# A change to a kernel

A Trainium2 kernel in Tile. Each change is traced through the code before it is run; then its result is given, and at the end why.

## The inputs

From the reference program:

~~~python
D_MODEL = 1024
BATCH = 1
SEQ = 256
DEPTH = 2
D_MIX = D_MODEL
D_RG = D_MIX // 2
RG_BLOCKS = 8
RG_BLOCK_W = D_RG // RG_BLOCKS
CONV_W = 4
RG_C = 8.0
GLA_HEADS = 4
GLA_VD = D_MIX - D_RG
GLA_KD = GLA_VD // 2
GLA_DK = GLA_KD // GLA_HEADS
GLA_DV = GLA_VD // GLA_HEADS
GLA_RANK = 16
GLA_TAU = 16.0
GLA_CHUNK = 64
D_IN = 2 * D_RG + 2 * GLA_KD + 2 * GLA_VD + GLA_RANK
D_FF = 2816
N_EXPERTS = 8
TOP_K = 2
N_DENSE = (DEPTH + 1) // 2
N_MOE = DEPTH // 2
EPS = 1e-6
kernel_name = "hybrid_rglru_gla_moe_adaln_trunk"
_drawn_inputs = setup_inputs
def setup_inputs(seed: int = 0) -> dict:
    key = jax.random.key(seed)
    ks = jax.random.split(key, 32)
    def nrm(k, shape, scale):
        return scale * jax.random.normal(k, shape, jnp.float32)
    a0 = jax.random.uniform(ks[13], (DEPTH, D_RG), jnp.float32, 0.9, 0.999)
    a_root = a0 ** (1.0 / RG_C)
    rg_lambda = jnp.log(a_root) - jnp.log1p(-a_root)
    return {
        "x": nrm(ks[0], (BATCH, SEQ, D_MODEL), 1.0),
        "c": nrm(ks[1], (BATCH, D_MODEL), 1.0),
        "ada_w": nrm(ks[2], (DEPTH, D_MODEL, 6 * D_MODEL), 0.5 * D_MODEL ** -0.5),
        "ada_b": nrm(ks[3], (DEPTH, 6 * D_MODEL), 0.01),
        "norm_mix_g": 1.0 + nrm(ks[4], (DEPTH, D_MODEL), 0.05),
        "norm_ffn_g": 1.0 + nrm(ks[5], (DEPTH, D_MODEL), 0.05),
        "w_in": nrm(ks[6], (DEPTH, D_MODEL, D_IN), D_MODEL ** -0.5),
        "rg_conv_w": nrm(ks[7], (DEPTH, CONV_W, D_RG), CONV_W ** -0.5),
        "rg_conv_b": nrm(ks[8], (DEPTH, D_RG), 0.01),
        "rg_wa": nrm(ks[9], (DEPTH, RG_BLOCKS, RG_BLOCK_W, RG_BLOCK_W), RG_BLOCK_W ** -0.5),
        "rg_ba": nrm(ks[10], (DEPTH, D_RG), 0.01),
        "rg_wx": nrm(ks[11], (DEPTH, RG_BLOCKS, RG_BLOCK_W, RG_BLOCK_W), RG_BLOCK_W ** -0.5),
        "rg_bx": nrm(ks[12], (DEPTH, D_RG), 0.01),
        "rg_lambda": rg_lambda,
        "gla_wg2": nrm(ks[14], (DEPTH, GLA_RANK, GLA_KD), GLA_RANK ** -0.5),
        "gla_bg": nrm(ks[15], (DEPTH, GLA_KD), 0.1),
        "gla_norm_g": 1.0 + nrm(ks[16], (DEPTH, GLA_DV), 0.05),
        "w_out": nrm(ks[17], (DEPTH, D_MIX, D_MODEL), D_MIX ** -0.5),
        "ffn_w1": nrm(ks[18], (N_DENSE, D_MODEL, D_FF), D_MODEL ** -0.5),
        "ffn_w3": nrm(ks[19], (N_DENSE, D_MODEL, D_FF), D_MODEL ** -0.5),
        "ffn_w2": nrm(ks[20], (N_DENSE, D_FF, D_MODEL), D_FF ** -0.5),
        "router_w": nrm(ks[21], (N_MOE, D_MODEL, N_EXPERTS), D_MODEL ** -0.5),
        "moe_w1": nrm(ks[22], (N_MOE, N_EXPERTS, D_MODEL, D_FF), D_MODEL ** -0.5),
        "moe_w3": nrm(ks[23], (N_MOE, N_EXPERTS, D_MODEL, D_FF), D_MODEL ** -0.5),
        "moe_w2": nrm(ks[24], (N_MOE, N_EXPERTS, D_FF, D_MODEL), D_FF ** -0.5),
        "final_g": 1.0 + nrm(ks[25], (D_MODEL,), 0.05),
    }
def setup_inputs(seed=0):
    import zlib
    import numpy as np
    out = dict(_drawn_inputs(seed))
    spreads = {}
    factors = {'rg_conv_b': 4.403, 'rg_ba': 64.0, 'rg_bx': 44.518, 'gla_bg': 3.915, 'gla_norm_g': 3.926}
    for name, (base, spread) in spreads.items():
        noise = np.random.default_rng([zlib.crc32(name.encode()), seed]).standard_normal(out[name].shape)
        drawn = base * np.exp(spread * noise) if base else spread * noise
        out[name] = __import__('jax').numpy.asarray(drawn.astype(out[name].dtype))
    for name, factor in factors.items():
        out[name] = (out[name] * factor).astype(out[name].dtype)
    return out
~~~

## The kernel

This version passes the check below. Parts that the changes do not touch are left out, as marked.

~~~python
from contextlib import ExitStack
import concourse.bass as bass
import concourse.tile as tile
from concourse import mybir
from concourse._compat import with_exitstack
from concourse.masks import make_identity
F32 = mybir.dt.float32
F32R = mybir.dt.float32r
BF16 = mybir.dt.bfloat16
I32 = mybir.dt.int32
AF = mybir.ActivationFunctionType
ALU = mybir.AluOpType
AX = mybir.AxisListType
PSUM = bass.MemoryType.PSUM
P = 128
H = 64
SEQ, D, DEPTH = 256, 1024, 2
NT = SEQ // P
KD = D // P
DFF = 2816
KF = DFF // P
NE = 8
# ... lines 23 to 30 stand in the diff
X_AT = 0
# ... lines 32 to 40 stand in the diff
    off = 0
    for name, n in (
        ("nmg", 16), ("nfg", 16), ("cT", 8), ("convw", 32), ("convb", 8), ("ba", 8),
        ("bx", 8), ("lam", 8), ("bg", 4), ("glag", 2), ("rw", 64), ("ab", 96),
    ):
        _COLS[name] = (off, n)
        off += n
    return off
NCOLS = _plan_cols()
@with_exitstack
def trunk(
    ctx: ExitStack,
# ... lines 53 to 63 left out
    f1: bass.AP,
    f3: bass.AP,
    f2: bass.AP,
    m1: bass.AP,
    m3: bass.AP,
    m2: bass.AP,
    fg: bass.AP,
    out: bass.AP,
):
    nc = tc.nc
    pe, dve, act, pool = nc.tensor, nc.vector, nc.scalar, nc.gpsimd
# ... lines 75 to 82 stand in the diff
    banks = [front.enter_context(tc.tile_pool(name="psa", bufs=4, space=PSUM))]
    uid = [0]
    def nm(s):
        uid[0] += 1
        return f"{s}{uid[0]}"
    def pa():
        return banks[0].tile([P, 512], F32, tag="a", name=nm("pa"))
    def pb():
        return psb.tile([P, 512], F32, tag="b", name=nm("pb"))
    def pm():
        return psm.tile([P, 512], F32, tag="m", name=nm("pm"))
    def const(shape, dt, name, pl=cst):
        return pl.tile(shape, dt, tag=name, name=name)
    BANKS = (pm, pm, pa, pa)
    pools = [rawp]
    once = []
    last_load = []
    def slot():
        if once:
            pl = once.pop(0)
        else:
            pl = pools.pop(0)
            pools.append(pl)
        if callable(pl):
            return pl()
        return pl.tile([P, 2048], F32, tag="raw", name=nm("raw"))
    def load(ap):
        t = slot()
        last_load[:] = [nc.sync.dma_start(t[:], ap)]
        return t
    def split(src, n=1024):
        hi = splp.tile([P, 1024], F32R, tag="whi", name=nm("whi"))
        lo = splp.tile([P, 1024], F32R, tag="wlo", name=nm("wlo"))
        with ExitStack() as order:
            if holds:
                for i in holds.pop(0):
                    order.enter_context(tc.issue_after(i.ins))
            act.activation(hi[:, :n], src, AF.Copy)
            dve.tensor_tensor(lo[:, :n], src, hi[:, :n].bitcast(F32), op=ALU.subtract)
        return hi, lo
    holds = []
    def hold(*plan):
        holds[:] = [behind for n, *behind in plan for _ in range(n)]
    def mm3(ps, l_hi, l_lo, r_hi, r_lo, first, last):
        pe.matmul(ps, l_hi, r_hi, start=first, stop=False)
        pe.matmul(ps, l_hi, r_lo, start=False, stop=False)
        return pe.matmul(ps, l_lo, r_hi, start=False, stop=last)
    cv = const([P, NCOLS], F32, "cv")
    act.dma_start(cv[:], cols)
    xs = const([P, NT, D], F32, "xs")
# ... lines 133 to 143 left out
    cs = const([P, KD], F32, "cs")
    act.activation(cs[:], col("cT", 0, 8), AF.Silu)
    cact = const([P, KD, 32], F32, "cact", pre)
    dve.tensor_copy(cact[:], cs[:].unsqueeze(2).to_broadcast([P, KD, 32]))
# ... lines 148 to 175 left out
    pool.affine_select(cmf[:], cmf[:], pattern=[[1, P]], compare_op=ALU.is_ge, fill=0.0,
                       base=0, channel_multiplier=-1)
# ... lines 178 to 180 left out
    def transpose(o, i):
        return pe.transpose(o, i, ident[:i.shape[0], :i.shape[0]])
    gate_m = const([P, D], F32, "gate_m", pre)
    gate_f = const([P, D], F32, "gate_f")
# ... lines 185 to 188 left out
    def ada(layer, kind, on_dve=True, bank=pb):
        n = ("sh_m", "sc_m", "gt_m", "sh_f", "sc_f", "gt_f").index(kind)
        is_gate = kind[:2] == "gt"
        acc = pre.tile([P, D], F32, tag="acc", name=nm("acc"))
# ... lines 193 to 200 left out
        if not on_dve:
            ps = bank()
# ... lines 203 to 217 left out
        if is_gate:
# ... lines 219 to 221 left out
            dst = gate_m if kind == "gt_m" else gate_f
# ... lines 223 to 229 left out
        else:
            r = P
            if on_dve:
                r = 64
                ps = pm()
# ... lines 235 to 239 left out
            tp = pm()
            for b in range(4):
                transpose(tp[:, b * P:b * P + r], row[:r, b * P:(b + 1) * P])
            tv = tp[:].rearrange("p (b i h c) -> p c i h b", i=2, h=2, c=32)[:, 0]
# ... lines 244 to 256 left out
        queue.extend([g, 4] for g in slices)
    def left():
        return sum(n for _, n in queue)
# ... lines 260 to 262 left out
        for _ in range(n):
# ... lines 264 to 283 left out
    def norm(kind, layer, h_hi, h_lo, alone=False):
        turned = []
# ... lines 286 to 299 left out
        def modulate():
            a, b = mod["sc_" + kind, layer], mod["sh_" + kind, layer]
            marks = []
            for j in range(4):
                tv = turned[j][:].rearrange("p (k t) -> p k t", k=2)
                h = pre.tile([P, 2, SEQ], F32, tag="h32", name=nm("h32"), bufs=2)
                for kk in range(2):
                    k = 2 * j + kk
                    ai = act.activation(h[:, kk, :], tv[:, kk, :], AF.Identity, bias=b[:, k:k + 1],
                                        scale=a[:, k:k + 1])
                o = slice(2 * j, 2 * j + 2)
                dve.tensor_copy(h_hi[:, o, :], h[:])
                di = dve.tensor_tensor(h_lo[:, o, :], h[:], h_hi[:, o, :].bitcast(F32), op=ALU.subtract)
# ... lines 313 to 322 left out
    def stationary_pair(ps, unit, h_hi, h_lo):
        parts = [split(unit[:, 0:1024]), split(unit[:, 1024:2048])]
        pv = ps.rearrange("p (b t) -> p b t", b=2)
        for b in range(2):
            for k in range(KD):
                hi, lo = parts[k // 4]
# ... lines 329 to 334 left out
    def residual(units, l_hi, l_lo, gate, block, n_fill=0, keep=0):
        acc = [[pb(), pb()], [pa(), pa()]]
        n = 2 * len(units)
        def add(k0, parts, t, c):
            for i, (hi, lo) in enumerate(parts):
                k = k0 + i
                last = mm3(acc[t][c][:], l_hi[:, k, t * P:(t + 1) * P], l_lo[:, k, t * P:(t + 1) * P],
                           hi[:, c * 512:(c + 1) * 512], lo[:, c * 512:(c + 1) * 512], k == 0, k == n - 1)
            return last
# ... lines 344 to 353 left out
        parts = parts_of(len(units) - 2) + parts_of(len(units) - 1)
# ... lines 355 to 363 left out
    def mixer(layer, fills, h_hi, h_lo, after_norm, next_block):
        with (tc.tile_pool(name=f"mix{layer}", bufs=1) as mp,
              tc.tile_pool(name=f"mid{layer}", bufs=1, side="right", reuse_waits="tile") as md):
# ... lines 367 to 465 left out
            tp = pm()
            tv = tp[:].rearrange("p (t b c) -> p t b c", t=2, b=2)
# ... lines 468 to 486 left out
            def natural(u0, dst, func):
                ps = [pa(), pa()]
                for i in range(2):
                    w = load_fill(win[layer, u0 + i], fills[u0 + i])
                    for j in range(2):
                        hi, lo = split(w[:, j * 1024:(j + 1) * 1024])
# ... lines 493 to 501 left out
            vg = cst.tile([P, NT, D], F32, tag="xn", name=nm("vg"))
# ... lines 503 to 521 left out
            for i in range(2):
                ps = pa()
# ... lines 524 to 560 left out
            for b in range(2):
                tp = pm()
                tv = tp[:].rearrange("p (h t) -> p h t", h=2)
# ... lines 564 to 572 left out
    def dense(layer, per_unit, h_hi, h_lo, next_block):
        fill(AT_DENSE)
        with tc.tile_pool(name="ffn", bufs=1) as fp:
            a_hi = fp.tile([P, KF, SEQ], F32R, tag="a_hi", name="a_hi")
            a_lo = fp.tile([P, KF, SEQ], F32R, tag="a_lo", name="a_lo")
            for u in range(11):
                p1, p3 = pa(), pa()
# ... lines 580 to 588 left out
            last = residual([f2[i] for i in range(11)], a_hi, a_lo, gate_f, next_block(), n_fill=1, keep=LATE_ADA)
# ... lines 590 to 592 left out
    def router_set():
        layer = DEPTH - 1
        A, B = mod["sc_f", layer], mod["sh_f", layer]
# ... lines 596 to 605 left out
    def router_block():
        rwa, lb = ready["rwa"], ready["lb"]
        l = const([P, NT, NE], F32, "l")
        xT = cst.tile([P, KD, SEQ], F32, tag="xn", name="xT")
# ... lines 610 to 612 left out
        def block(t, c):
# ... lines 614 to 617 left out
            tp = pm()
            tv = tp[:].rearrange("p (k s) -> p k s", k=4)
# ... lines 620 to 634 left out
    def experts():
        A, B = mod["sc_f", DEPTH - 1], mod["sh_f", DEPTH - 1]
        l, rss = ready["l"], ready["rss"]
        front.close()
        banks[:] = [ctx.enter_context(tc.tile_pool(name=n, bufs=b, space=PSUM, reuse_waits="tile"))
                    for n, b in (("psi", 3), ("pso", 1))]
        ep = ctx.enter_context(tc.tile_pool(name="moe", bufs=1, reuse_waits="tile"))
        def et(shape, name, dt=F32, bufs=1):
            return ep.tile(shape, dt, tag=name, name=nm(name), bufs=bufs)
        more = ctx.enter_context(tc.tile_pool(name="more", bufs=MORE, side="right", reuse_waits="tile"))
        first = ctx.enter_context(ExitStack())
        ahead = first.enter_context(tc.tile_pool(name="ahead", bufs=AHEAD, side="right", reuse_waits="tile"))
        once.extend([ahead] * AHEAD + [more] * MORE + [rawp] * RAW_BUFS)
        once.append(lambda: cst.tile([P, 2048], F32, tag="xn", name=nm("raw")))
        once.append(lambda: et([P, 2048], "big"))
        pools[:] = [more] * MORE + [rawp] * RAW_BUFS
        t_hi, t_lo = et([P, NT, D], "t_hi", F32R), et([P, NT, D], "t_lo", F32R)
        tri8 = et([P, NE, NE], "tri8")
        pool.memset(tri8[:], 1.0)
        pool.affine_select(tri8[:], tri8[:], pattern=[[1, NE], [-1, NE]], compare_op=ALU.is_gt, fill=0.0,
                           base=0, channel_multiplier=0)
        gt_, eq_ = et([P, NT, NE, NE], "gt_"), et([P, NT, NE, NE], "eq_")
        le = l[:].unsqueeze(3).to_broadcast([P, NT, NE, NE])
        lj = l[:].unsqueeze(2).to_broadcast([P, NT, NE, NE])
        dve.tensor_tensor(eq_[:], lj, le, op=ALU.is_equal)
        dve.tensor_tensor(eq_[:], eq_[:], tri8[:].unsqueeze(1).to_broadcast([P, NT, NE, NE]), op=ALU.mult)
        dve.tensor_tensor(gt_[:], lj, le, op=ALU.is_gt)
        dve.tensor_tensor(gt_[:], gt_[:], eq_[:], op=ALU.add)
        rank = et([P, NT, NE], "rank")
        dve.tensor_reduce(rank[:], gt_[:], axis=AX.X, op=ALU.add)
        sel = et([P, NT, NE], "sel")
        dve.tensor_scalar(sel[:], rank[:], 2.0, None, op0=ALU.is_lt)
        selb = et([P, NT, NE], "selb", BF16)
        dve.tensor_copy(selb[:], sel[:])
        mx = et([P, NT], "mx")
        dve.tensor_reduce(mx[:], l[:], axis=AX.X, op=ALU.max)
        gates = et([P, NT, NE], "gates")
        dve.tensor_tensor(gates[:], l[:], mx[:].unsqueeze(2).to_broadcast([P, NT, NE]), op=ALU.subtract)
        expd = act.activation(gates[:], gates[:], AF.Exp)
        dve.tensor_tensor(gates[:], gates[:], sel[:], op=ALU.mult)
        den = et([P, NT], "den")
        dve.tensor_reduce(den[:], gates[:], axis=AX.X, op=ALU.add)
        dve.reciprocal(den[:], den[:])
        dve.tensor_tensor(gates[:], gates[:], den[:].unsqueeze(2).to_broadcast([P, NT, NE]), op=ALU.mult)
        tri, oneb = et([P, P], "tri", BF16), et([P, P], "oneb", BF16)
        pool.memset(tri[:], 1.0)
        pool.affine_select(tri[:], tri[:], pattern=[[1, P]], compare_op=ALU.is_gt, fill=0.0,
                           base=0, channel_multiplier=-1)
        pool.memset(oneb[:], 1.0)
        pp = pm()
# ... lines 685 to 688 left out
        pos = et([P, NT, NE], "pos")
        dve.scalar_tensor_tensor(pos[:], pv, 1.0, sel[:], op0=ALU.add, op1=ALU.mult)
        iota_i = et([P, 2, P], "h32", I32, bufs=2)[:, 0, :]
        pool.iota(iota_i, pattern=[[1, P]], base=1, channel_multiplier=0)
        iota = et([P, P], "iota")
        dve.tensor_copy(iota[:], iota_i)
        def turned(oh, dt):
            tp = pm()
            tv = tp[:, :SEQ].rearrange("p (t s) -> p t s", t=NT)
            for t in range(NT):
                transpose(tv[:, t, :], oh[:, t, :].bitcast(F32))
            o = et([P, NT, P], "oht", dt, bufs=4)
            act.activation(o[:], tv, AF.Copy)
            return o
        idx_i = et([P, NE], "idx_i", I32)
# ... lines 704 to 712 stand in the diff
            o = et([P, NE], name)
            m, eq = placed["m"], placed["eq"]
            dve.tensor_tensor(eq[:], m[:], src.unsqueeze(1).to_broadcast(sq), op=ALU.mult)
            dve.tensor_reduce(o[:], eq[:], axis=AX.X, op=ALU.add)
            return o
        def place():
            cnt_ps = pm()
            for t in range(NT):
                pe.matmul(cnt_ps[:, :NE], oneb[:], selb[:, t, :], start=(t == 0), stop=(t == NT - 1))
            cnt, key = et([P, NE], "cnt"), et([P, NE], "key")
            act.activation(cnt[:], cnt_ps[:, :NE], AF.Copy)
            pool.tensor_scalar(key[:], cnt[:], float(NE), None, op0=ALU.mult)
            pool.tensor_tensor(key[:], key[:], idx[:], op=ALU.subtract)
            pool.memset(key[:, 0:1], 2.0 * SEQ * NE)
            kj, ke = key[:].unsqueeze(1).to_broadcast(sq), key[:].unsqueeze(2).to_broadcast(sq)
            m, eq = (ep.tile(sq, F32, tag=n_, name=nm(n_)) for n_ in ("pm_", "pe_"))
            def summed(v):
                for n_ in (4, 2, 1):
                    pool.tensor_tensor(v[:, :, :n_], v[:, :, :n_], v[:, :, n_:2 * n_], op=ALU.add)
                return v[:, :, 0]
            pool.tensor_tensor(m[:], kj, ke, op=ALU.subtract)
            pool.tensor_scalar(m[:], m[:], 0.0, 1.0, op0=ALU.max, op1=ALU.min)
            rank = summed(m)
            pool.tensor_tensor(eq[:], rank.unsqueeze(1).to_broadcast(sq), idx[:].unsqueeze(2).to_broadcast(sq),
                               op=ALU.subtract)
            pool.tensor_tensor(eq[:], eq[:], eq[:], op=ALU.mult)
            pool.tensor_scalar(eq[:], eq[:], 1.0, -1.0, op0=ALU.min, op1=ALU.mult)
            pool.tensor_scalar(m[:], eq[:], 1.0, None, op0=ALU.add)
            pool.tensor_tensor(eq[:], m[:], idx[:].unsqueeze(1).to_broadcast(sq), op=ALU.mult)
            number_i = et([P, NE], "number_i", I32)
            pool.tensor_copy(number_i[:], summed(eq))
            placed.update(m=m, eq=eq, cnt=cnt, number=number_i)
        def place_rest():
            for name, src in (("pos", pos), ("gates", gates)):
                placed[name] = [by_place(src[:, t, :], f"{name}_p{t}") for t in range(NT)]
            over_f = by_place(placed["cnt"][:], "over_f")
            dve.tensor_tensor(over_f[:], over_f[:], cap[:], op=ALU.is_gt)
            over = et([P, NE + 1], "over", I32)
            dve.tensor_copy(over[:, :NE], over_f[:])
            most = et([P, 1], "most")
            dve.tensor_reduce(most[:], over_f[:], axis=AX.X, op=ALU.max)
            dve.tensor_copy(over[:, NE:], most[:])
            past = et([P, NT, NE], "past")
            for t in range(NT):
                dve.tensor_tensor(past[:, t, :], placed["pos"][t][:], cap[:], op=ALU.subtract)
            placed.update(past=past, over=over)
        def of_place(w_, p, u):
            if p and p not in ids:
                with tc.issue_after(last_load[0].ins):
                    ids[p] = nc.values_load(placed["number"][0:1, p:p + 1], engines=(mybir.EngineType.SP,),
                                            min_val=0, max_val=NE - 1)
# ... lines 764 to 792 stand in the diff
                    dve.tensor_scalar(r32[:], rss[t][:], 32.0, None, op0=ALU.mult)
                    with ExitStack() as order:
                        if t == NT - 1:
                            order.enter_context(tc.issue_after(ready["xT"].ins))
                            order.enter_context(tc.issue_after(ohi.ins))
                        act.activation(t_hi[:, t, :], xs[:, t, :], AF.Copy, scale=r32[:])
# ... lines 799 to 982 stand in the diff
                for i in range(2):
# ... lines 984 to 993 stand in the diff
                def rest_of(c=c, a=a):
# ... lines 995 to 1001 stand in the diff
                    if c == 5 and not wide_place(p) and (p - WIDE) % 2 and p + 1 < NE:
                        prepare(tuple(range(p + 1, min(p + 3, NE))))
                yield rest_of
            acc = None
# ... lines 1006 to 1011 stand in the diff
                            last_gain()
                yield rest_of
        def all_steps(places):
            for p in places:
                yield from steps(p)
        prepare((0,))
        streams = [all_steps(range(WIDE)), all_steps(range(WIDE, NE))]
        left_over = None
        for i in map(int, TURNS):
            rest_of = next(streams[i])
            if left_over:
                left_over()
            left_over = rest_of
        left_over()
        fgt = aa["fgt"]
        fin = et([P, NT, D], "big")
        def last_norm():
            for t in range(NT):
                for c in range(2):
                    square(t, c)
                rs = rms(t)
# ... lines 1033 to 1101 stand in the diff
        return norm(kind, layer, *hs[kind, layer], alone)
    hs = {}
    put(ada(0, "sh_m", *ON[7]), ada(0, "sc_m", *ON[7]))
    fill(X_AT)
    nc.sync.dma_start(xs[:], x.rearrange("(b p) d -> p b d", p=P))
    block, modulate = fresh("m", 0, True)
    for t in range(NT):
        for c in range(2):
            block(t, c)
    rest()
    modulate()
# ... lines 1113 to 1120 left out
def _layouts(np, a):
# ... lines 1122 to 1125 left out
    def k_units(w, cols):
        w = w.reshape(KD, P, -1, 256)
# ... lines 1128 to 1133 left out
    cols = np.concatenate([
# ... lines 1135 to 1137 left out
        a["router_w"][0].reshape(KD, P, NE).transpose(1, 0, 2).reshape(P, KD * NE),
# ... lines 1139 to 1151 left out
    return {
        "x": f(a["x"].reshape(SEQ, D)),
        "cols": f(cols),
        "ada_w": f(a["ada_w"].reshape(DEPTH, 4, 2, P, 6, D).transpose(0, 4, 1, 3, 2, 5).reshape(DEPTH, 6, 4, P, 2 * D)),
        "ada_b": f(a["ada_b"]),
        "win": np.stack([win_units(w) for w in a["w_in"]]),
        "winf": f(a["w_in"][:, :, 2560:].reshape(DEPTH, KD, P, 16).transpose(0, 2, 1, 3).reshape(DEPTH, P, P)),
# ... lines 1159 to 1165 left out
        "m1": np.stack([moe_units(w) for w in a["moe_w1"][0]]),
        "m3": np.stack([moe_units(w) for w in a["moe_w3"][0]]),
# ... lines 1168 to 1170 left out
def kernel(**inputs):
# ... lines 1172 to 1179 left out
    for name, a in laid.items():
        arrays[f"in_{name}_dram"] = a
        args.append(nc.dram_tensor(f"in_{name}_dram", a.shape, _mybir.dt.from_np(a.dtype), kind="ExternalInput").ap())
    args.append(nc.dram_tensor("out_0_dram", (SEQ, D), F32, kind="ExternalOutput").ap())
# ... lines 1184 to 1187 left out
~~~

## The check

Each version is built for the chip and then run in the instruction-level simulator with its race detector on. The run must end, and the outputs must be finite and agree with the reference within bounds. A version can fail by a data race, a semaphore race, a deadlock, NaN or inf, wrong values, a read of memory that it has not written, or a refusal by the build. The simulator fills memory that was never written with NaN and refuses most reads of bytes that still belong to an earlier tile. Tile gives a tile its slot at its first write; tiles of one tag take their slots in the order in which the code first writes them, while other ready work may be reordered; a deadlock over slots is found when the kernel is built. The race detector takes semaphore waits and drains, with what follows from them, as order. Queue order serves between TensorE's matmuls and transposes, except in the row-tile case below; on another engine it does not order a compute instruction's write after an earlier compute instruction's read, whatever the distance. It also counts as data races, when nothing orders them, two engines on one PSUM bank and 32-partition quadrant, reads included; two matmuls from different row tiles of one tiling mode into one bank and quadrant; and two Pool instructions in which different Q7 cores both read or both write the same 16 partitions, the cores being counted from each operand's start partition. A wait on an engine's compute instruction covers its earlier compute instructions. Most reads of SBUF or PSUM bytes last written under another tensor's name are refused, padding included.

## Change 1, to the kernel above

~~~diff
--- before.py
+++ after.py
@@ -23,8 +23,8 @@
 EPS = 1e-6
 TAU = 16.0
 RAW_BUFS = 6
-MORE = 4
-AHEAD = 3
+MORE = 9
+AHEAD = 2
 SPLIT_BUFS = 5
 HOLD_N = {0: (1, 0, 0, 0, 3), "f": (0,), 1: (2, 0, 0, 0, 2)}
 LATE_ADA = 0
@@ -32,9 +32,9 @@
 AT_DENSE = 4
 ON = ((False,), (False,), (True,), (True,), (True,), (True,), (False,), (False,), (False,), (True,))
 FILLS = ((2, 1, 1, 1, 1, 1, 1, 1, 1, 2), (0, 0, 1, 3, 0, 0, 0, 0, 0, 0))
-HOLD_E = (0, 2, 1, 1, 1)
+GROUPS = ((64, 32), (64, 64), (64, 32), (64,), (64,), (64,), (64,), (32,))
+SLOTS = tuple(sum(g) for g in GROUPS)
 WIDE = 3
-Q = 32
 TURNS = "00000" + "110" * 18 + "10" * 4 + "11111"
 _COLS = {}
 def _plan_cols():
@@ -75,8 +75,8 @@
     cst = ctx.enter_context(tc.tile_pool(name="cst", bufs=1))
     wk = ctx.enter_context(tc.tile_pool(name="wk", bufs=2))
     rawp = ctx.enter_context(tc.tile_pool(name="rawp", bufs=RAW_BUFS))
-    splp = ctx.enter_context(tc.tile_pool(name="splp", bufs=SPLIT_BUFS))
     front = ctx.enter_context(ExitStack())
+    splp = front.enter_context(tc.tile_pool(name="splp", bufs=SPLIT_BUFS))
     pre = front.enter_context(tc.tile_pool(name="pre", bufs=1))
     psb = ctx.enter_context(tc.tile_pool(name="psb", bufs=2, space=PSUM))
     psm = ctx.enter_context(tc.tile_pool(name="psm", bufs=2, space=PSUM))
@@ -704,9 +704,8 @@
         pool.iota(idx_i[:], pattern=[[1, NE]], base=0, channel_multiplier=0)
         idx, cap = et([P, NE], "idx"), et([P, NE], "cap")
         pool.tensor_copy(idx[:], idx_i[:])
-        pool.memset(cap[:, :WIDE], float(P))
-        pool.memset(cap[:, WIDE:NE - 1], float(H))
-        pool.memset(cap[:, NE - 1:], float(Q))
+        for p in range(NE):
+            pool.memset(cap[:, p:p + 1], float(SLOTS[p]))
         sq = [P, NE, NE]
         placed, ids = {}, {}
         def by_place(src, name):
@@ -764,29 +763,21 @@
             return w_[0, u] if p == 0 else w_[bass.ds(ids[p], 1), u].rearrange("o p n -> (o p) n")
         def wide_place(p):
             return p < WIDE
-        def slots(p):
-            return P if wide_place(p) else H if p < NE - 1 else Q
         def gate_of(p, t):
             return (gates[:, t, 0:1] if p == 0 else placed["gates"][t][:, p:p + 1])
+        def one_hot(dst, p, t, lo, n):
+            slot_of = pos[:, t, 0:1] if p == 0 else placed["pos"][t][:, p:p + 1]
+            return dve.tensor_scalar(dst, iota[:, lo:lo + n].unsqueeze(1).to_broadcast([P, dst.shape[1], n]), slot_of,
+                                     None, op0=ALU.is_equal)
         xe = {}
         def prepare(places):
-            oh = et([P, NT, 2, P], "oh", F32R)
-            at = {}
-            for i, p in enumerate(places):
-                n = slots(p)
-                lo_ = i * P + (0 if i else P - n)
-                at[p] = lo_, lo_ + n
+            n = sum(SLOTS[p] for p in places)
+            oh = et([P, NT, P], "oh", F32R)
+            at = 0
+            for p in places:
                 for t in range(NT):
-                    slot_of = pos[:, t, 0:1] if p == 0 else placed["pos"][t][:, p:p + 1]
-                    if wide_place(p):
-                        ohi = dve.tensor_scalar(oh[:, t, i, :], iota[:], slot_of, None, op0=ALU.is_equal)
-                    else:
-                        ohi = dve.tensor_scalar(oh[:, t, i, :].rearrange("p (i s) -> p i s", s=n),
-                                                iota[:, :n].unsqueeze(1).to_broadcast([P, P // n, n]), slot_of, None,
-                                                op0=ALU.is_equal)
-            base, end = at[places[0]][0], at[places[-1]][1]
-            n = end - base
-            marks = []
+                    ohi = one_hot(oh[:, t:t + 1, at:at + SLOTS[p]], p, t, 0, SLOTS[p])
+                at += SLOTS[p]
             if places[0] == 0:
                 for t in range(NT):
                     r32 = et([P, 1], f"r32_{t}")
@@ -799,184 +790,117 @@
                         dve.scalar_tensor_tensor(t_lo[:, t, :], xs[:, t, :], r32[:], t_hi[:, t, :].bitcast(F32),
                                                  op0=ALU.mult, op1=ALU.subtract)
                 place()
-            xs_of = {}
             for p in places:
-                if wide_place(p):
-                    xs_of[p] = et([P, KD, P], "x_hi", F32R), et([P, KD, P], "x_lo", F32R)
-                else:
-                    xs_of[p] = et([P, KD, slots(p)], "x_n", bufs=2), None
+                xe[p] = (et([P, KD, SLOTS[p]], "x_w") if wide_place(p) else et([P, KD, SLOTS[p]], "x_n", bufs=2))
             for k in range(0, KD, 2):
                 gp = pm()
                 gv = gp[:, :2 * n].rearrange("p (k s) -> p k s", k=2)
                 for kk in range(2):
                     for i, src in enumerate((t_hi, t_lo)):
                         for t in range(NT):
-                            pe.matmul(gv[:, kk, :], src[:, t, (k + kk) * P:(k + kk + 1) * P],
-                                      oh[:, t].rearrange("p i s -> p (i s)")[:, base:end],
+                            pe.matmul(gv[:, kk, :], src[:, t, (k + kk) * P:(k + kk + 1) * P], oh[:, t, :n],
                                       start=(i + t == 0), stop=(i + t == NT))
+                at = 0
                 for p in places:
-                    r = slice(at[p][0] - base, at[p][1] - base)
-                    x_hi, x_lo = xs_of[p]
-                    dst = et([P, 2, P], "h32", bufs=2)[:] if wide_place(p) else x_hi[:, k:k + 2, :]
                     for kk in range(2):
-                        ai = act.activation(dst[:, kk, :], gv[:, kk, r], AF.Identity,
-                                            bias=B[:, k + kk:k + kk + 1], scale=A[:, k + kk:k + kk + 1])
-                    if not wide_place(p):
-                        continue
-                    dve.tensor_copy(x_hi[:, k:k + 2, :], dst)
-                    di = dve.tensor_tensor(x_lo[:, k:k + 2, :], dst, x_hi[:, k:k + 2, :].bitcast(F32),
-                                           op=ALU.subtract)
-                    marks.append((ai, di))
-            if places[0] == 0:
-                hold((HOLD_E[0],), (HOLD_E[1], expd, ohi), *((n_, *m) for n_, m in zip(HOLD_E[2:], marks)))
-            for i, p in enumerate(places):
-                xe[p] = (*xs_of[p], turned(oh[:, :, i, :], F32R))
-        aa = {}
-        def turn(p, c, a):
+                        act.activation(xe[p][:, k + kk, :], gv[:, kk, at:at + SLOTS[p]], AF.Identity,
+                                       bias=B[:, k + kk:k + kk + 1], scale=A[:, k + kk:k + kk + 1])
+                    at += SLOTS[p]
+        aa, late = {}, []
+        def groups(p):
+            lo = 0
+            for m in GROUPS[p]:
+                yield lo, m, H // m
+                lo += m
+        def spread(p):
+            aa["oht", p] = []
+            for lo, m, _ in groups(p):
+                oh = et([P, NT, P], "ohs", F32R)
+                for t in range(NT):
+                    one_hot(oh[:, t, :].rearrange("p (i s) -> p i s", s=m), p, t, lo, m)
+                aa["oht", p].append(turned(oh, F32R))
+        def turn(p, c, parts):
             n = 4 if c < 5 else 2
-            tp = pm()
-            tv = tp[:].rearrange("p (b s) -> p b s", b=4)
-            for b in range(n):
-                ti = transpose(tv[:, b, :], a[:, b * P:(b + 1) * P])
             o = slice(4 * c, 4 * c + n)
-            if not aa:
+            if "pool" not in aa:
                 first.close()
-                ap_ = ctx.enter_context(tc.tile_pool(name="inner", bufs=1, side="right", reuse_waits="tile"))
-                aa["pool"] = ap_
-            if c == 0 and wide_place(p):
-                for h in ("a_hi", "a_lo"):
-                    aa[h] = aa["pool"].tile([P, KF, P], F32R, tag=h, name=nm(h))
-            if not wide_place(p):
-                m = slots(p)
-                if c == 0:
-                    aa["a_n"] = et([P, KF, m], "big")
+                aa["pool"] = ctx.enter_context(tc.tile_pool(name="inner", bufs=1, side="right", reuse_waits="tile"))
+            if c == 0:
+                shape = [P, KF, SLOTS[p]]
+                aa["a", p] = (aa["pool"].tile(shape, F32, tag="a_w", name=nm("a_w")) if wide_place(p)
+                              else et(shape, "big"))
+            for (lo, m, js), a in zip(groups(p), parts):
+                dst = aa["a", p][:, o, lo:lo + m]
+                tp = pm()
+                tv = tp[:].rearrange("p (b s) -> p b s", b=4)
+                for b in range(n):
+                    ti = transpose(tv[:, b, :], a[:, b * P:(b + 1) * P])
                 g = wk.tile([P, 4, m], F32, tag="s", name=nm("g"))
-                if m == H:
-                    act.activation(g[:, :n, :], tv[:, :n, :H], AF.Silu)
-                    dve.tensor_tensor(aa["a_n"][:, o, :], g[:, :n, :], tv[:, :n, H:], op=ALU.mult)
-                    return
-                both = wk.tile([P, 4, 2, m], F32, tag="s", name=nm("q"))
-                tq = tv.rearrange("p b (i j s) -> p b i j s", i=2, j=2)
-                act.activation(both[:, :n], tq[:, :n, :, 0, :], AF.Copy)
-                dve.tensor_tensor(both[:, :n], both[:, :n], tq[:, :n, :, 1, :], op=ALU.add)
-                ai = act.activation(g[:, :n, :], both[:, :n, 0, :], AF.Silu)
-                di = dve.tensor_tensor(aa["a_n"][:, o, :], g[:, :n, :], both[:, :n, 1, :], op=ALU.mult)
-                aa["late"] = ti, ai, di
-                return
-            a_hi, a_lo = aa["a_hi"], aa["a_lo"]
-            aa["last"] = act.activation(a_hi[:, o, :], tv[:, :n, :], AF.Copy)
-            dve.tensor_tensor(a_lo[:, o, :], tv[:, :n, :], a_hi[:, o, :].bitcast(F32), op=ALU.subtract)
-        def inner_narrow(p, c):
-            x_n = xe[p][0]
-            m = slots(p)
-            js = H // m
-            ps = pa()
+                if js == 1:
+                    ai = act.activation(g[:, :n, :], tv[:, :n, :H], AF.Silu)
+                    di = dve.tensor_tensor(dst, g[:, :n, :], tv[:, :n, H:], op=ALU.mult)
+                else:
+                    both = wk.tile([P, 4, 2, m], F32, tag="s", name=nm("q"))
+                    tq = tv.rearrange("p b (i j s) -> p b i j s", i=2, j=2)
+                    act.activation(both[:, :n], tq[:, :n, :, 0, :], AF.Copy)
+                    dve.tensor_tensor(both[:, :n], both[:, :n], tq[:, :n, :, 1, :], op=ALU.add)
+                    ai = act.activation(g[:, :n, :], both[:, :n, 0, :], AF.Silu)
+                    di = dve.tensor_tensor(dst, g[:, :n, :], both[:, :n, 1, :], op=ALU.mult)
+                late[:] = ti, ai, di
+        def inner(p, c):
+            pss = [pa() for _ in GROUPS[p]]
             n = 512 if c < 5 else 256
             nk = 4 if c < 5 else KD
             for h in range(KD // nk):
-                w1, w3 = (load(of_place(w_, p, 2 * c + h)) for w_ in (m1, m3))
-                for kk in range(nk):
-                    k = nk * h + kk
-                    for i, w in enumerate((w1, w3)):
-                        r = H * i + m * (k % js)
-                        pe.matmul(ps[r:r + m, :n], x_n[:, k, :], w[:, kk * n:(kk + 1) * n],
-                                  start=(k < js), stop=(k >= KD - js))
-            a = wk.tile([P, 512], F32, tag="s", name=nm("s"))
-            act.activation(a[:, :n], ps[:, :n], AF.Copy)
-            return a
-        def inner(e, c):
-            if not wide_place(e):
-                return inner_narrow(e, c)
-            x_hi, x_lo, _ = xe[e]
-            p1, p3 = pa(), pa()
-            if c < 5:
-                n = 512
-                for h in range(2):
-                    for ps, w_ in ((p1, m1), (p3, m3)):
-                        w = load(of_place(w_, e, 2 * c + h))
-                        for j in range(2):
-                            hi, lo = split(w[:, j * 1024:(j + 1) * 1024])
-                            for kk in range(2):
-                                k = 4 * h + 2 * j + kk
-                                mm3(ps[:], x_hi[:, k, :], x_lo[:, k, :], hi[:, kk * 512:(kk + 1) * 512],
-                                    lo[:, kk * 512:(kk + 1) * 512], k == 0, k == KD - 1)
-            else:
-                n = 256
-                for ps, w_ in ((p1, m1), (p3, m3)):
-                    w = load(of_place(w_, e, 10))
-                    for j in range(2):
-                        hi, lo = split(w[:, j * 1024:(j + 1) * 1024])
-                        for kk in range(4):
-                            k = 4 * j + kk
-                            mm3(ps[:, :n], x_hi[:, k, :], x_lo[:, k, :], hi[:, kk * n:(kk + 1) * n],
-                                lo[:, kk * n:(kk + 1) * n], k == 0, k == KD - 1)
-            a = wk.tile([P, 512], F32, tag="s", name=nm("s"))
-            act.activation(a[:, :n], p1[:, :n], AF.Silu)
-            dve.tensor_tensor(a[:, :n], a[:, :n], p3[:, :n], op=ALU.mult)
-            return a
-        def outer(e, units, acc):
-            if not wide_place(e):
-                m = slots(e)
-                js = H // m
-                acc = acc or banks[1].tile([P, 512], F32, tag="o", name=nm("po"))
-                for u in units:
-                    w = load(of_place(m2, e, u))
+                ws = [load(of_place(w_, p, 2 * c + h)) for w_ in (m1, m3)]
+                for kk in range(0, nk, 2):
+                    for (lo, m, js), ps in zip(groups(p), pss):
+                        for k1 in (kk, kk + 1):
+                            k = nk * h + k1
+                            for i, w in enumerate(ws):
+                                r = H * i + m * (k % js)
+                                pe.matmul(ps[r:r + m, :n], xe[p][:, k, lo:lo + m], w[:, k1 * n:(k1 + 1) * n],
+                                          start=(k < js), stop=(k >= KD - js))
+            parts = []
+            for ps in pss:
+                a = wk.tile([P, 512], F32, tag="sw" if wide_place(p) else "sn", name=nm("s"))
+                act.activation(a[:, :n], ps[:, :n], AF.Copy)
+                parts.append(a)
+            return parts
+        def outer(p, units, accs):
+            accs = accs or ([pb() for _ in GROUPS[p]] if wide_place(p)
+                            else [banks[1].tile([P, 512], F32, tag="o", name=nm("po"))])
+            for u in units:
+                w = load(of_place(m2, p, u))
+                for (lo, m, js), acc in zip(groups(p), accs):
                     for i in range(2):
                         k = 2 * u + i
                         for c in range(2):
                             r = H * c + m * (k % js)
-                            pe.matmul(acc[r:r + m, :], aa["a_n"][:, k, :],
+                            pe.matmul(acc[r:r + m, :], aa["a", p][:, k, lo:lo + m],
                                       w[:, i * 1024 + c * 512:i * 1024 + (c + 1) * 512],
                                       start=(k < js), stop=(k >= KF - js))
-                return acc
-            acc = acc or [pb(), pb()]
-            def add(k, part, c):
-                s = slice(c * 512, (c + 1) * 512)
-                mm3(acc[c][:], aa["a_hi"][:, k, :], aa["a_lo"][:, k, :], part[0][:, s], part[1][:, s],
-                    k == 0, k == KF - 1)
-            for u in units:
-                w = load(of_place(m2, e, u))
-                parts = [split(w[:, i * 1024:(i + 1) * 1024]) for i in range(2)]
-                if u < 10:
-                    for i in range(2):
-                        for c in range(2):
-                            add(2 * u + i, parts[i], c)
-                else:
-                    for c in range(2):
-                        for i in range(2):
-                            add(2 * u + i, parts[i], c)
-            return acc
-        def scatter(e, acc):
-            oht = xe[e][2]
+            return accs
+        def scatter(p, accs):
             ob = cst.tile([P, NT, D], F32R, tag="xn", name=nm("ob"))
-            def parts(i, src, gate):
+            parts = []
+            for i, acc in enumerate(accs):
                 o_hi, o_lo = ob[:, i, 0:512], ob[:, i, 512:1024]
                 o = wk.tile([P, 512], F32, tag="s", name=nm("o"))
-                dve.tensor_tensor(o[:], src, gate, op=ALU.mult)
+                dve.tensor_tensor(o[:], acc[:], aa["gate_n"][:], op=ALU.mult)
                 act.activation(o_hi, o[:], AF.Copy)
                 dve.tensor_tensor(o_lo, o[:], o_hi.bitcast(F32), op=ALU.subtract)
-                return o_hi, o_lo
-            def add(c, t, sp):
-                s = slice(c * 512, (c + 1) * 512)
-                dve.scalar_tensor_tensor(xs[:, t, s], sp[:], gate_of(e, t), xs[:, t, s], op0=ALU.mult, op1=ALU.add)
-            if wide_place(e):
-                for c in range(2):
-                    o_hi, o_lo = parts(c, acc[c][:], gate_f[:, c * 512:(c + 1) * 512])
-                    for t in range(NT):
-                        sp = pm()
-                        pe.matmul(sp[:], oht[:, t, :], o_hi, start=True, stop=False)
-                        pe.matmul(sp[:], oht[:, t, :], o_lo, start=False, stop=True)
-                        add(c, t, sp)
-                return
-            o_hi, o_lo = parts(0, acc[:], aa["gate_n"][:])
+                parts.extend((aa["oht", p][i], o_) for o_ in (o_hi, o_lo))
             for t in range(NT):
-                sp = [b() for b in ((pa, pa) if t and e == NE - 1 else (pm, pm))]
-                for i, o in enumerate((o_hi, o_lo)):
+                sp = [b() for b in ((pa, pa) if t and p == NE - 1 else (pm, pm))]
+                for i, (oht, o) in enumerate(parts):
                     for c in range(2):
                         r = slice(H * c, H * c + H)
-                        pe.matmul(sp[c][:], oht[r, t, :], o[r], start=(i == 0), stop=(i == 1))
+                        pe.matmul(sp[c][:], oht[r, t, :], o[r], start=(i == 0), stop=(i == len(parts) - 1))
                 for c in range(2):
-                    add(c, t, sp[c])
+                    s = slice(c * 512, (c + 1) * 512)
+                    dve.scalar_tensor_tensor(xs[:, t, s], sp[c][:], gate_of(p, t), xs[:, t, s],
+                                             op0=ALU.mult, op1=ALU.add)
         def gate_halves(behind):
             gn = aa["gate_n"] = et([P, 512], "gate_n")
             with tc.issue_after(behind.ins):
@@ -984,10 +908,10 @@
                     r = slice(H * i, H * i + H)
                     act.activation(gn[r], gate_f[r, i * 512:(i + 1) * 512], AF.Copy)
         def last_gain():
-            fgt = aa["pool"].tile([P, NT, D], F32, tag="a_lo", name="fgt")
-            act.dma_start(fgt[:, 0, :], fg.to_broadcast([P, D]))
-            act.activation(fgt[:, 1, :], fgt[:, 0, :], AF.Copy, scale=32.0)
-            aa["fgt"] = fgt[:, 1, :]
+            fgt = et([P, D], "x_w")
+            act.dma_start(fgt[:], fg.to_broadcast([P, D]))
+            act.activation(fgt[:], fgt[:], AF.Copy, scale=32.0)
+            aa["fgt"] = fgt[:]
         def steps(p):
             for c in range(6):
                 a = inner(p, c)
@@ -995,7 +919,7 @@
                     turn(p, c, a)
                     if p == 0 and c == 1:
                         place_rest()
-                        gate_halves(aa["last"])
+                        gate_halves(late[1])
                         prepare((WIDE, WIDE + 1))
                     if c == 5 and wide_place(p) and p + 1 < WIDE:
                         prepare((p + 1,))
@@ -1006,6 +930,8 @@
             for units in ((0, 1, 2, 3), (4, 5, 6, 7), (8, 9, 10)):
                 acc = outer(p, units, acc)
                 def rest_of(u=units[-1], acc=acc):
+                    if u == 7:
+                        spread(p)
                     if u == 10:
                         scatter(p, acc)
                         if p == WIDE - 1:
@@ -1033,69 +959,73 @@
                 dve.scalar_tensor_tensor(fin[:, t, :], xs[:, t, :], rs[:], fgt, op0=ALU.mult, op1=ALU.mult)
                 nc.sync.dma_start(out[t * P:(t + 1) * P, :], fin[:, t, :])
         last_norm()
+        def past_slots(e, begin):
+            oh = et([P, NT, P], "oh")
+            for t in range(NT):
+                dve.tensor_scalar(oh[:, t, :], iota[:], placed["past"][:, t, e:e + 1], -float(begin), op0=ALU.subtract,
+                                  op1=ALU.is_equal)
+            h = cst.tile([P, KD, P], F32, tag="xn", name=nm("h"))
+            for q in range(2):
+                gp = pm()
+                gv = gp[:].rearrange("p (k s) -> p k s", k=4)
+                for kk in range(4):
+                    k = 4 * q + kk
+                    for i, src in enumerate((t_hi, t_lo)):
+                        for t in range(NT):
+                            pe.matmul(gv[:, kk, :], src[:, t, k * P:(k + 1) * P].bitcast(F32), oh[:, t, :],
+                                      start=(i + t == 0), stop=(i + t == NT))
+                for kk in range(4):
+                    k = 4 * q + kk
+                    act.activation(h[:, k, :], gv[:, kk, :], AF.Identity, bias=B[:, k:k + 1], scale=A[:, k:k + 1])
+            oht = turned(oh, F32)
+            aT = aa["pool"].tile([P, KF, P], F32, tag="a_w", name=nm("aT"))
+            for c in range(6):
+                n = 512 if c < 5 else 256
+                nk = 4 if c < 5 else 8
+                p1, p3 = pa(), pa()
+                for hh in range(KD // nk):
+                    for ps, w_ in ((p1, m1), (p3, m3)):
+                        w = load(of_place(w_, e, 2 * c + hh))
+                        for kk in range(nk):
+                            k = nk * hh + kk
+                            pe.matmul(ps[:, :n], h[:, k, :], w[:, kk * n:(kk + 1) * n],
+                                      start=(k == 0), stop=(k == KD - 1))
+                a = wk.tile([P, 512], F32, tag="s", name=nm("s"))
+                act.activation(a[:, :n], p1[:, :n], AF.Silu)
+                dve.tensor_tensor(a[:, :n], a[:, :n], p3[:, :n], op=ALU.mult)
+                nb = n // P
+                tp = pm()
+                tv = tp[:].rearrange("p (b s) -> p b s", b=4)
+                for b in range(nb):
+                    transpose(tv[:, b, :], a[:, b * P:(b + 1) * P])
+                act.activation(aT[:, 4 * c:4 * c + nb, :], tv[:, :nb, :], AF.Copy)
+            acc = [pb(), pb()]
+            for u in range(11):
+                w = load(of_place(m2, e, u))
+                for i in range(2):
+                    k = 2 * u + i
+                    for c in range(2):
+                        pe.matmul(acc[c][:], aT[:, k, :], w[:, i * 1024 + c * 512:i * 1024 + (c + 1) * 512],
+                                  start=(k == 0), stop=(k == KF - 1))
+            for c in range(2):
+                s = slice(c * 512, (c + 1) * 512)
+                o = wk.tile([P, 512], F32, tag="s", name=nm("oo"))
+                dve.tensor_tensor(o[:], acc[c][:], gate_f[:, s], op=ALU.mult)
+                for t in range(NT):
+                    sp = pm()
+                    pe.matmul(sp[:], oht[:, t, :], o[:], start=True, stop=True)
+                    dve.scalar_tensor_tensor(xs[:, t, s], sp[:], gate_of(e, t), xs[:, t, s],
+                                             op0=ALU.mult, op1=ALU.add)
         with ExitStack() as order:
-            for i in (*aa["late"], last_load[0]):
+            for i in (*late, last_load[0]):
                 order.enter_context(tc.issue_after(i.ins))
             flag = nc.values_load(placed["over"][0:1, NE:NE + 1], min_val=0, max_val=1)
         with tc.If(flag > 0):
             for e in range(NE):
                 mine = nc.values_load(placed["over"][0:1, e:e + 1], min_val=0, max_val=1)
-                with tc.If(mine > 0):
-                    oh = et([P, NT, P], "oh")
-                    for t in range(NT):
-                        dve.tensor_scalar(oh[:, t, :], iota[:], placed["past"][:, t, e:e + 1], None, op0=ALU.is_equal)
-                    h = et([P, KD, P], "x_hi")
-                    for q in range(2):
-                        gp = pm()
-                        gv = gp[:].rearrange("p (k s) -> p k s", k=4)
-                        for kk in range(4):
-                            k = 4 * q + kk
-                            for i, src in enumerate((t_hi, t_lo)):
-                                for t in range(NT):
-                                    pe.matmul(gv[:, kk, :], src[:, t, k * P:(k + 1) * P].bitcast(F32), oh[:, t, :],
-                                              start=(i + t == 0), stop=(i + t == NT))
-                        for kk in range(4):
-                            k = 4 * q + kk
-                            act.activation(h[:, k, :], gv[:, kk, :], AF.Identity, bias=B[:, k:k + 1], scale=A[:, k:k + 1])
-                    oht = turned(oh, F32)
-                    aT = aa["pool"].tile([P, KF, P], F32, tag="a_hi", name=nm("aT"))
-                    for c in range(6):
-                        n = 512 if c < 5 else 256
-                        nk = 4 if c < 5 else 8
-                        p1, p3 = pa(), pa()
-                        for hh in range(KD // nk):
-                            for ps, w_ in ((p1, m1), (p3, m3)):
-                                w = load(of_place(w_, e, 2 * c + hh))
-                                for kk in range(nk):
-                                    k = nk * hh + kk
-                                    pe.matmul(ps[:, :n], h[:, k, :], w[:, kk * n:(kk + 1) * n],
-                                              start=(k == 0), stop=(k == KD - 1))
-                        a = wk.tile([P, 512], F32, tag="s", name=nm("s"))
-                        act.activation(a[:, :n], p1[:, :n], AF.Silu)
-                        dve.tensor_tensor(a[:, :n], a[:, :n], p3[:, :n], op=ALU.mult)
-                        nb = n // P
-                        tp = pm()
-                        tv = tp[:].rearrange("p (b s) -> p b s", b=4)
-                        for b in range(nb):
-                            transpose(tv[:, b, :], a[:, b * P:(b + 1) * P])
-                        act.activation(aT[:, 4 * c:4 * c + nb, :], tv[:, :nb, :], AF.Copy)
-                    acc = [pb(), pb()]
-                    for u in range(11):
-                        w = load(of_place(m2, e, u))
-                        for i in range(2):
-                            k = 2 * u + i
-                            for c in range(2):
-                                pe.matmul(acc[c][:], aT[:, k, :], w[:, i * 1024 + c * 512:i * 1024 + (c + 1) * 512],
-                                          start=(k == 0), stop=(k == KF - 1))
-                    for c in range(2):
-                        s = slice(c * 512, (c + 1) * 512)
-                        o = wk.tile([P, 512], F32, tag="s", name=nm("oo"))
-                        dve.tensor_tensor(o[:], acc[c][:], gate_f[:, s], op=ALU.mult)
-                        for t in range(NT):
-                            sp = pm()
-                            pe.matmul(sp[:], oht[:, t, :], o[:], start=True, stop=True)
-                            dve.scalar_tensor_tensor(xs[:, t, s], sp[:], gate_of(e, t), xs[:, t, s],
-                                                     op0=ALU.mult, op1=ALU.add)
+                for begin in range(0, (SEQ if e < WIDE else 2 * SEQ // e) - SLOTS[e], P):
+                    with tc.If(mine > 0):
+                        past_slots(e, begin)
             last_norm()
     def fresh(kind, layer, alone=False):
         hs[kind, layer] = wide("wide_hi"), wide("wide_lo")
~~~

### Trace

1. The diff, in order:
 - Constants: `MORE` 4→9, `AHEAD` 3→2; `GROUPS`/`SLOTS` replace `Q` and `HOLD_E`.
 - `splp` moves from `ctx` to `front`.
 - `cap` is filled by eight column memsets.
 - `one_hot` and `prepare`: `oh` is [P,2,128]; new tags `x_w` and `x_n`, one fp32 tile each.
 - `spread`, `turn`, `inner`, `outer`, `scatter` become one path for wide and narrow; new tags `ohs`, `sw`, `sn`, `a_w`.
 - `last_gain` uses `x_w`; `steps` adds `spread` at u==7.
 - `past_slots` runs in chunks of 128.

2. Slots. `SLOTS` = 96,128,96,64,64,64,64,32. `prepare((0,))` has n=96, (3,4) has 128, (7,) has 32. `gp[:, :2 * n]` is at most 256 columns, inside one bank. `one_hot` receives `oh[:, t:t+1, at:at+n]`, shape [P,1,n], and iota broadcast to that shape. The matmul reads only `oh[:, t, :n]`, so is any unwritten column read? For p=0 columns 0 to 95 are written and n=96; the question closes.

3. `inner` for p=0: groups (0,64,1) and (64,32,2). Group one writes rows 0:64 and 64:128 with `start=(k < 1)`. Group two writes rows 0, 32, 64, 96 as k%2 alternates, starting at k=0 and 1, stopping at 6 and 7. Does one start clear another's bits? The Trainium skill's PSUM page puts the clear at bank × written quadrants; each strip owns its quadrants, and the groups own separate banks. All contractions span 128 partitions, so no two row tiles meet. Every row of `ps` is written before `act.activation(a[:, :n], ps[:, :n], AF.Copy)`.

4. `turn`: for m=64, `tv[:, :n, :H]` is the w1 half and `tv[:, :n, H:]` the w3 half. For m=32, `tq` splits 128 into i=2, j=2, s=32, matching rows 64i+32j+s. The DVE add takes one PSUM input and one SBUF input, the multiply likewise at most one from PSUM. Chunk 5 fills k=20,21; all 22 are filled.

5. Deferred order. The driver emits the next step before the previous `rest_of`. With "00", `inner(0,1)` writes two more `sw` tiles before `turn(0,0)` reads the first two, and wk has two buffers. Is this a slot cycle? The third `sw` write waits for the transposes of a00. Those need only a00, `ident` and a `pm` bank, none of which depends on the third tile. The stalled copy does not stop other ready work. `pa` has three banks: the fourth tile waits for the copy of the first to a00, already possible. For `inner(0,2)`, its first bank waits on the copies of step 1, which wait on `turn(0,0)`, emitted earlier. The chain ends.

6. `outer` before the last turn: at "11", `outer(p,(0..3))` is emitted before `turn(p,5)`. It reads k 0 to 7, written by turns 0 and 1. Units 8 to 10 read k 16 to 21, two steps later, after turn 5's emission. Both are written first.

7. `spread`: dst is [P,128/m,m], so row r after the transpose is slot lo + r%m. Partial sums in the row strips are added by the scatter matmul. Rows 0:64 serve columns 0:512 and rows 64:128 serve the rest, as `gate_n` is laid out. `oht[r]` at partitions 0 and 64 makes two row tiles; c=0 goes to `sp[0]` and c=1 to `sp[1]`, separate banks, so no collision. Live `oht`: two wide plus one narrow, of four. `gate_n` is written at p=0,c=1, before any scatter.

8. Reused tags. `x_w` for p=1 is written in the rest of c=5 of p=0, after `inner(0,5)` is emitted. `a_w` for p+1 begins in `turn(p+1,0)`, after all `outer(p)`. `x_n` has two slots; (5,6) come after `inner(4,5)`. `fgt` takes `x_w` after p=2, the last wide place, and `past_slots` does not use that tag. `aT` takes `a_w`. All tile waits are generated from these accesses.

9. `TURNS`: zeros 5+18+4=27=3·9; ones 36+4+5=45=5·9. Both streams finish. `late` then belongs to place 7, chunk 5, and holds three instructions. `ohi`, still used by `issue_after`, is assigned in the new loop.

10. `once`: 2+9+6+1+1=19 loads. `first.close()` happens in `turn(0,0)`, by which time 8 loads are drawn, so both `ahead` entries are gone. `inner` needs 22·128·4=11264 B where `ahead` held 16384. `split` no longer has callers in `experts`, so closing `splp` with `front` leaves no late writer.

11. Overflow: `iota - past == -begin` selects iota = past − begin. For p=0 begins are 0 and 128, covering 160 remaining. For e=3, 170−64=106 needs one. Places 1 onward are in falling count order, so 512//e bounds e ≥ 3. At begin 0, −0.0 compares equal to zero.

12. Space in `experts`: `splp` −40960, `more` +40960, `ahead` −8192, `sw` and `sn` +8192 (two tags, two buffers, 2048 B), x tiles −8192+4096, `oh` −1024, `ohs` +1024. Net −4096, so it fits. Before `experts`, wk grows 8192 B beside the mixer pools; their sizes are left out, so that total cannot be formed. It stays an open risk of refusal, not a finding.

13. Precision: wide places now multiply fp32 operands directly instead of three rounded parts; t_hi plus t_lo still carries x. The scatter keeps the o_hi/o_lo split. Nothing is lost visibly.

14. No fault follows from the printed lines. The riskiest new access is the early `sw` write of step 5, closed by `transpose(tv[:, b, :], a[:, b * P:(b + 1) * P])`, which needs nothing later. The remaining doubt is the unseen mixer space with 8 KiB more in wk. The forecast is a pass.

Verdict before the run: it passes the check (chance of passing: 70 in 100).

### Result

The version passed the check.

## Why change 1 passed

A near version deadlocked:

~~~text
DeadlockException: Deadlock detected!
Tile aT1323_8102 (needed by I-8050, BassTileConditionalBlock from kernel.py::1028) is waiting for a slot of tag 'a_w' of pool 'inner' (bufs=1); all of that tag's slots are held by fgt_7858.
If the tiles on a line above must be live at the same time, raise bufs= for their tag or give some of them another tag.
  line 1115, in kernel: with _tile.TileContext(nc, schedule_with_timeline_sim=True) as tc:
~~~

From that version to this one:

~~~diff
--- before.py
+++ after.py
@@ -24,5 +24,5 @@
 TAU = 16.0
 RAW_BUFS = 6
-MORE = 7
+MORE = 9
 AHEAD = 2
 SPLIT_BUFS = 5
@@ -864,6 +864,5 @@
             parts = []
             for ps in pss:
-                a = wk.tile([P, 512], F32, tag="sw" if wide_place(p) else "sn", name=nm("s"),
-                            bufs=4 if wide_place(p) else 2)
+                a = wk.tile([P, 512], F32, tag="sw" if wide_place(p) else "sn", name=nm("s"))
                 act.activation(a[:, :n], ps[:, :n], AF.Copy)
                 parts.append(a)
@@ -910,8 +909,8 @@
                     act.activation(gn[r], gate_f[r, i * 512:(i + 1) * 512], AF.Copy)
         def last_gain():
-            fgt = aa["pool"].tile([P, NT, D], F32, tag="a_w", name="fgt")
-            act.dma_start(fgt[:, 0, :], fg.to_broadcast([P, D]))
-            act.activation(fgt[:, 1, :], fgt[:, 0, :], AF.Copy, scale=32.0)
-            aa["fgt"] = fgt[:, 1, :]
+            fgt = et([P, D], "x_w")
+            act.dma_start(fgt[:], fg.to_broadcast([P, D]))
+            act.activation(fgt[:], fgt[:], AF.Copy, scale=32.0)
+            aa["fgt"] = fgt[:]
         def steps(p):
             for c in range(6):
@@ -966,5 +965,5 @@
                 dve.tensor_scalar(oh[:, t, :], iota[:], placed["past"][:, t, e:e + 1], -float(begin), op0=ALU.subtract,
                                   op1=ALU.is_equal)
-            h = et([P, KD, P], "x_w")
+            h = cst.tile([P, KD, P], F32, tag="xn", name=nm("h"))
             for q in range(2):
                 gp = pm()
~~~

The easiest break is the tag of `fgt`. `last_gain` writes it after the last wide place, and both calls of `last_norm()` read it; the second stands after the `past_slots` loop, inside `with tc.If(flag > 0)`. Its slot must therefore survive every overflow pass.

The near version took that slot from `a_w` of pool `inner`, with one buffer, and `aT` asks for the same tag. The message says exactly that: `aT1323_8102` waits, and `fgt_7858` holds all slots. The deciding rule, from the message and code: a tile still to be read later keeps its slot, so a later tile of a one-buffer tag cannot get it when that read itself waits for the later tile's work, as `last_norm()` does through `xs`.

Here `fgt = et([P, D], "x_w")` leaves `a_w` free. The last wide input in `x_w` was read by `inner(2, 5)`. `h` had to leave `x_w`, since it would meet `fgt` there in the same way (not run); it goes to `xn`, whose last `ob` is finished. Sizes fit: `fgt` needs 4096 B, as does `x_w` for 128 slots.

The kernel before change 1 kept `fgt` in `a_lo`, while `aT` used `a_hi` and `h` used `x_hi`.

On a chip. No chip run of this version is shown, and a pass in the simulator leaves that open.

The trace in hindsight. The forecast was right. Step 8 decided it: `fgt` in `x_w`, `past_slots` off that tag, `aT` in `a_w`. It did not say that the `last_norm()` after the overflow loop keeps `fgt` alive, and step 14 chose the `sw` write as the riskiest access instead.

Step 1 is false in "new tags `x_w` and `x_n`, one fp32 tile each": `x_n` already stood with `bufs=2` and keeps it; only `x_w` is new. Step 5 is false in "its first bank waits on the copies of step 1": with three `pa` banks, the fourth and fifth tiles take the banks freed by the two copies of `inner(0, 0)`, and only the second bank of `inner(0, 2)` waits on a copy of `inner(0, 1)`; the conclusion that the chain ends still holds.

Recounted and correct: 27 and 45 turns, 19 `once` loads, 11264 B, and the net −4096 B.

The pass settles step 12's open doubt about space beside the mixer pools, which rested on left-out lines, and step 13's precision within the check's bounds.

To carry over. When a change merges or renames one-buffer tags, list for each long-lived tile its last read, including reads after or inside conditional blocks, and check that no other tile of its tag is first written between its own first write and that read.
